# A change to a kernel

A Trainium2 kernel in raw Bass. Each change is traced through the code before it is run; then its result is given, and at the end why.

## The inputs

From the reference program:

~~~python
D_MODEL = 1024
BATCH = 1
SEQ = 512
DEPTH = 1
DEC_BATCH = 8
DEC_SEQ = 1
PAST_LEN = 2048
PAGE_SIZE = 128
HEAD_DIM = 64
D_MIX = D_MODEL
GROUP_W = D_MIX // 4
C_CONV = GROUP_W
H_NSA = GROUP_W // HEAD_DIM
H_MOBA = GROUP_W // HEAD_DIM
C_POOL = GROUP_W
CONV_W = 31
L_CMP = 32
CMP_STRIDE = 16
L_SEL = 64
N_SEL = 16
WINDOW = 512
MOBA_BLOCK = 256
MOBA_TOPK = 3
POOL_WINDOWS = (2, 4, 8, 16)
POOL_GROUPS = len(POOL_WINDOWS)
POOL_GW = C_POOL // POOL_GROUPS
POOL_MAX = max(POOL_WINDOWS)
D_FF = 4 * D_MODEL
ALPHA = (2 * DEPTH) ** 0.25
BETA = (8 * DEPTH) ** -0.25
LN_EPS = 1e-5
Q_CHUNK = 64
WIN_QBLOCK = 128
ATTN_SCALE = HEAD_DIM ** -0.5
N_CONV_IN = 2 * C_CONV
N_NSA_Q = H_NSA * HEAD_DIM
N_NSA_KV = 6 * HEAD_DIM
N_NSA_G = 3 * H_NSA
N_MOBA_IN = 3 * H_MOBA * HEAD_DIM
N_POOL_IN = C_POOL
N_IN = N_CONV_IN + N_NSA_Q + N_NSA_KV + N_NSA_G + N_MOBA_IN + N_POOL_IN
IN_SPLITS = tuple(int(s) for s in np.cumsum([N_CONV_IN, N_NSA_Q, N_NSA_KV, N_NSA_G, N_MOBA_IN]))
~~~

The reference program's inputs, by name, type and shape:

~~~text
x_prompt: float32 [1, 512, 1024]
x_sample: float32 [8, 1, 1024]
cache_moba_kv: float32 [1, 160, 128, 2, 4, 64]
cache_nsa_kv: float32 [1, 160, 128, 4, 64]
state_nsa_win: float32 [1, 8, 512, 2, 64]
state_conv: float32 [1, 8, 30, 256]
state_pool: float32 [1, 8, 15, 256]
page_table: int32 [8, 16]
w_in: float32 [1, 1024, 2188]
conv_dw: float32 [1, 31, 256]
conv_dw_b: float32 [1, 256]
conv_ln_g: float32 [1, 256]
conv_ln_b: float32 [1, 256]
conv_pw: float32 [1, 256, 256]
nsa_cmp_pos: float32 [1, 2, 32, 64]
nsa_cmp_w1: float32 [1, 2, 2048, 64]
nsa_cmp_w2: float32 [1, 2, 64, 64]
pool_w: float32 [1, 4, 64, 64]
pool_scale: float32 [1, 256]
w_out: float32 [1, 1024, 1024]
ln1_g: float32 [1, 1024]
ln1_b: float32 [1, 1024]
w_up: float32 [1, 1024, 4096]
w_down: float32 [1, 4096, 1024]
ln2_g: float32 [1, 1024]
ln2_b: float32 [1, 1024]
~~~

## The kernel

This version passes the check below. Parts that the changes do not touch are left out, as marked.

~~~python
import concourse.bass as bass
from concourse import mybir
from contextlib import ExitStack
import numpy as np
F32 = mybir.dt.float32
F32R = mybir.dt.float32r
BF16 = mybir.dt.bfloat16
I32 = mybir.dt.int32
ALU = mybir.AluOpType
ACT = mybir.ActivationFunctionType
AX = mybir.AxisListType
P = 128
D = 1024
KT = D // P
T, B = 512, 8
NT = T + B
HALF = NT // 2
NX = NT + 2
H, HD = 4, 64
PAGE, PAGES = 128, 16
NPOOL = 160
NCHUNK = 128
NCMP = NCHUNK - 1
NCMP_P = T // 16 - 1
NSELB = 33
CW = 31
ALPHA = 2.0 ** 0.25
EPS = 1e-5
NEG = -1e30
FF = 4 * D
NG = 4
QT = T // P
S_CMP, S_Q, S_KSEL, S_KWIN, S_V, S_GATE, S_CA, S_CG, S_PO, S_MQ, S_MK, S_MV = 0, 1, 3, 4, 5, 6, 7, 9, 11, 13, 15, 17
NSLOT = 19
PANEL_SLOT = [S_CA, S_CG, S_CMP, S_Q, S_Q + 1, S_CA + 1, S_CG + 1, S_PO, S_PO + 1, S_MQ, S_MQ + 1,
              S_KSEL, S_V, S_MK, S_MK + 1, S_MV, S_MV + 1]
NSA_PANEL = 5
N_IN_PANELS = len(PANEL_SLOT)
NGATE, GW = 12, 32
ROW_SLOTS = [(S_GATE, S_KSEL, S_V, S_KWIN), (S_Q, S_Q + 1, S_MQ, S_MQ + 1), (S_MK, S_MK + 1, S_MV, S_MV + 1)]
MIX_SLOT = [S_CA, S_CA + 1, S_Q, S_Q + 1, S_MQ, S_MQ + 1, S_PO, S_PO + 1]
MIX_ORDER = [0, 1, 6, 7, 2, 3, 4, 5]
OUT0 = N_IN_PANELS
FFN = []
# ... lines 45 to 47 left out
N_PANELS = FF0 + len(FFN)
NRAW, NW = 3, 2
NCONSTS = 7
C_ID, C_MASK, C_COVER, C_DELTA, C_HM, C_INVC, C_INVW, C_PICK, C_GSUM, C_HM4 = 0, 128, 318, 351, 359, 363, 395, 397, 413, 425
NCONST = 429
M_ID, M_CAUS, M_CMP = 0, 128, 256
V_DW, V_DWB, V_CG, V_CB, V_PS, V_G1, V_B1, V_G2, V_B2, V_POS, V_W2, V_PW, V_PO = (
    0, 62, 64, 66, 68, 70, 78, 86, 94, 102, 134, 198, 710)
NVEC = 966
ROWS = [r for _i in range(QT) for r in [("cmp", 0, _i)] + [(_k, _t, _i) for _k in ("sel", "win") for _t in range(2)]]
NR0 = len(ROWS)
ROWS += [("moba", _t, _i) for _i in reversed(range(QT)) for _t in range(2)]
NR = len(ROWS)
COLS = [c for _t in range(2) for c in [("cmp", _t, 0)] + [(_k, _t, _j) for _k in ("sel", "win") for _j in range(QT)]]
COLS += [("moba", _t, _j) for _t in range(2) for _j in range(QT)]
NC = len(COLS)
OUTS_OF = [("nsa", 0), ("nsa", 1), ("moba", 0), ("moba", 1)]
BRANCH = {"cmp": 0, "sel": 1, "win": 2, "moba": 3}
def out_of(n):
    kind, t, j = COLS[n]
    return OUTS_OF.index(("moba" if kind == "moba" else "nsa", t))
COL_FIRST = [n == 0 or out_of(n) != out_of(n - 1) for n in range(NC)]
COL_LAST = [n == NC - 1 or out_of(n) != out_of(n + 1) for n in range(NC)]
MU = B * 4
MB = MU // 2
def col_banks(n):
    return (0, 3) if COLS[n][0] == "moba" and n % 2 else (4, 5)
ATT_PANEL = 13
ROW_PIECES = (4, 9, 9, 6)
MB1, PAIR_T = 10, 10.5
SELV_POOL = (1, 3, 5)
NCN = sum(c[0] != "moba" for c in COLS)
ALONE = CW
TAPS = [(k, 0) for k in range(ALONE)]
for _q in range(CW):
    TAPS += [(ALONE + _q, 0)] * (ALONE + _q < CW) + [(_q, 1)]
TAPS_BEHIND = {1: 6, 2: 6, 3: 6, 4: 6, 5: 7, 6: 8, 7: 8, 8: 8, 9: 7}
PIECES = 4
def timeline():
# ... lines 87 to 89 left out
    def panel(i, mid=()):
        out = []
        ahead = 2 if i >= OUT0 else 1
        if i + ahead < N_PANELS and i + ahead != OUT0:
            out.append(("split", i + ahead))
        if i + NRAW + ahead - 1 < N_PANELS and (i >= OUT0 or i + NRAW < OUT0):
            out.append(("load_panel", i + NRAW + ahead - 1))
        out.append(("mm", i))
        out += list(mid)
        out.append(("evac", i))
        return out
    def spread(atoms, extras):
        out = []
        n = len(atoms)
        for q, s in enumerate(atoms):
            out.append(s)
            out += [e for e in extras[q * len(extras) // n:(q + 1) * len(extras) // n] if e]
        return out
    def pieces(i, first, n, extras):
        out = [s for s in panel(i) if s[0] not in ("mm", "evac")]
        atoms = [s for q in range(n) for s in (("mm", i, q, n), ("row", first + q))]
        if i == ATT_PANEL:
            r = [s for s in atoms if s[0] == "row"]
            m = [("mm", i, q, KT) for q in range(KT)]
            return (out + m[:1] + [("kv", B)] + m[1:3] + [("csc", 0)] + m[3:4] + [("zcols", 0)] + m[4:6] + r[:1] + m[6:7] + r[1:2] + m[7:8]
                    + [("evac", i)] + extras + r[2:])
        if i == N_IN_PANELS - 1:
            atoms = [s for q in range(n) for s in (("mm", i, q, n + 2), ("row", first + q))]
            return out + spread(atoms, extras) + [("lse", 0), ("lse", 1)] + [("mm", i, q, n + 2) for q in (n, n + 1)] + [("evac", i)]
        return out + spread(atoms[:-1] + [("evac", i), atoms[-1]], extras)
    def merged(*streams):
        steps = [s for stream in streams for s in stream]
        return [s for _, s in sorted(steps, key=lambda p: p[0])]
# ... lines 123 to 125 left out
    M = lambda lo, hi: [s for g in range(lo, hi) for s in (("mu", g), None, ("mt", g), None, ("mp", g), None)]
# ... lines 127 to 182 left out
            tl += [("cpw", 0), ("load_lo", 0)]
    rows = []
    head = [(0, ("out_z", 0)), (0, ("prep", 0)), (0.3, ("zrow", 2)), (0.5, ("vrow", 0)), (0.6, ("vrow", 1)),
            (2.5, ("lset", 0)), (2.6, ("lset", 1)), (3.3, ("own", 0)), (7.7, ("own", 1)), (12.1, ("own", 2)), (3.4, ("msplit", 0)), (7.8, ("msplit", 1))]
    units = []
    for g in range(MB1, MB):
        at_ = 1 + PAIR_T * (g - MB1)
        units += [(at_, ("mu", g)), (at_ + 3, ("mt", g)), (at_ + 4.5, ("mp", g))]
        units += [(at_, ("selv", k)) for k in range(6 * (g - MB1), 6 * (g - MB1 + 1)) if k < 4 * B]
    end = 1 + PAIR_T * (MB - MB1)
# ... lines 193 to 209 left out
    last = [(end, ("statm", 0)), (end + 0.1, ("combm", 0)), (end + 6.5, ("combe", 1)), (end + 8, ("combm", 1)), (end + 9.5, ("combm", 2)), (end + 12, ("backm", 0)), (end + 15.5, ("mpv", 0)), (end + 19, ("finm", 0)),
            (end + 25, ("msplit", 6)), (end + 25, ("msplit", 7))]
    tl += merged(head, rows, units, join, cols, last)
    def tail(n, m):
        out = {1: [("xsum", n)]}.get(m, [])
        out = out + [("pre", n, k) for k in {2: (3, 4), 3: (5,), 4: (6, 7)}.get(m, ())]
        return out + [("xs", n, k) for k in {2: (0,), 3: (1, 2), 4: (3, 4), 5: (5,), 6: (6,), 7: (7,)}.get(m, ())]
# ... lines 217 to 220 left out
        step = panel(i, [("smean", 1)] if k == 2 else [])
# ... lines 222 to 231 left out
TL = timeline()
Y_POOL_SUB = (3, 4, 5, 6, 7)
Y_ORDER = range(KT)
ACC = []
# ... lines 236 to 242 left out
NACC1 = ACC.index(("mm", OUT0))
NACC0 = ACC.index(("mm", ATT_PANEL))
NACCF = ACC.index(("mm", FF0))
PAIR = [1 if NACC0 <= n < NACC1 else (n + (n < NACC0)) % 2 if n < NACCF else (0, 1, 3)[(n - NACCF) % 3] for n in range(len(ACC))]
ACC_NO = {k: n for n, k in enumerate(ACC)}
def split_no(n):
    return PIECES + n
def reader(key):
    kind, n = key
    if kind == "mm":
        return int(n >= OUT0)
    return {"pool": 0, "gate": 0, "cmean": 1, "cvar": 0, "cpw": 0}[kind]
def nread(key):
    r = reader(key)
    return sum(reader(k) == r for k in ACC[:ACC_NO[key] + 1])
USES = [[], [], [], []]
for _s in TL:
    _k, _n = _s[:2]
    _banks = {"csc": (0,), "ctr": (1,), "cimp": (0, 1), "win": (0, 1), "mp": (1,), "mt": (1,), "stat": (2,), "backa": (2,), "st": (2,), "fina": (2,),
              "statm": (0, 1, 2), "backm": (2,), "mpv": (1, 2), "finm": (1,)}.get(_k, ())
    if _k in ("zrow", "vrow"):
        _banks = (_n % 2,)
    if _k == "mu":
        _banks = (0,)
    if _k == "lset":
        _banks = (2 + _n,)
    for _b in _banks:
        USES[_b].append(_s)
def nth(bank, step):
    return USES[bank].index(step)
def build(nc, a, o):
    ctx = ExitStack()
    with ctx:
        def sem(name):
            return ctx.enter_context(nc.semaphore(name))
        at = [16512]
        def place(name, shape, dt=F32, offset=None):
            size = 4
            for s in shape[1:]:
                size *= s
            if offset is None:
                offset = at[0]
                at[0] += (size + 31) // 32 * 32
            return nc.alloc_sbuf_tensor_at(name, shape, dt, offset=offset)
        o_xres = at[0]
        xres = place("xres", [P, KT, NT])
        o_op = at[0]
# ... lines 290 to 297 left out
        o_a = at[0]
        w1 = place("w1", [P, 16, P])
# ... lines 300 to 303 left out
        winK = place("winK", [P, B, 256], F32, o_a)
        winV = place("winV", [P, B, 4, HD], F32, o_a + 8192)
        PT = place("PT", [P, 2, 2, T], F32, o_a + 16384)
        moba_hi = place("moba_hi", [P, 2, 4, 512], F32, o_a + 24576)
        moba_ring = [moba_lo[:, 0], moba_lo[:, 1], moba_hi[:, 0], moba_hi[:, 1]]
        selV = [place(f"selV{b}", [P, PAGES, HD], F32, o_raw + ((OUT0 + b) % NRAW if b < NRAW else b) * PAGES * HD * 4 if b < B - 1 else o_op + (KT + 6) * NT * 4) for b in range(B)]
        WB = place("WB", [B, 11, P], F32, o_op + 2 * NT * 4)
# ... lines 311 to 321 left out
        def centred(eng, n, k):
            if k < 3:
                eng.wait_ge(ln_d, 3 * n + k + 1)
            else:
                read(eng, ("mm", (OUT0, N_PANELS - KT)[n] + k))
# ... lines 327 to 330 left out
        def wslot(i):
            return i % NW if i < OUT0 else (i - OUT0) % (NW + 1)
        def wtiles(two, third, i):
            return third[:, :, :] if wslot(i) == NW else two[:, wslot(i)]
        def wuser(i):
            return max([m for m in range(i) if wslot(m) == wslot(i)], default=None)
# ... lines 337 to 343 left out
        OM = place("OM", [P, MB, HD], F32, o_a)
# ... lines 345 to 351 left out
        cst = place("cst", [P, NCONST])
        o_vec = at[0]
        vec = place("vec", [P, NVEC])
        nmR = place("nmR", [P, QT, 16], F32, o_vec + (V_PW + 2) * 4)
        lR = place("lR", [P, QT, 16], F32, o_vec + (V_PW + 2) * 4 + 256)
        pick = place("pick", [P, 16], F32R, o_vec + (V_PW + 2) * 4 + 512)
        QNa = place("QNa", [P, B, 32])
        QNb = place("QNb", [P, B, 32])
        QM = place("QM", [P, 2, B, 36])
        vc = place("vc", [P, B, HD])
# ... lines 362 to 366 left out
        own = place("own", [P, 256], F32, o_hu)
# ... lines 368 to 399 left out
        nmC, lC = st[:, 192:194], st[:, 194:196]
        g0 = st[:, 196:198]
        ident = cst[:, C_ID:C_ID + P]
        masks = cst[:, C_MASK:C_COVER].bitcast(BF16)
        shift = place("shift", [P, 2, T], F32R, o_op + (KT + 2) * NT * 4 + 4096)
        mblk = lambda v, k: v.rearrange("p (b s) -> p s b", s=2)[:, k, :]
        stats = [[nmS[:, :, p] for p in range(4)], [nmS[:, :, p] for p in range(4, 8)],
                 [lS[:, :, p] for p in range(4)], [lS[:, :, p] for p in range(4, 8)], [nmW, lW]]
        statsm = [[mblk(v, k) for k in range(2)] for v in (nmM, gM, lM)]
        assert at[0] <= 229344, at[0]
        psum = ctx.enter_context(nc.psum_tensor("psum", [P, 8, 512], F32))
        def acc(key):
            p = PAIR[ACC_NO[key]]
            return psum[:, 2 * p:2 * p + 2, :]
        def read(eng, key):
            eng.wait_ge(acc_read[reader(key)], nread(key))
        def bank_read(eng, k, step):
            eng.wait_ge(bfree[k], nth(k, step) + 1)
        raw_in = [sem(f"raw_in{i}") for i in range(NRAW)]
        xk_in = [sem(f"x_in{k}") for k in range(KT)]
        x_in, small_in, w1_in, ids_in = sem("x_in"), sem("small_in"), sem("w1_in"), sem("ids_in")
        nsa_in = [sem(f"nsa_in{i}") for i in range(2)]
        moba_in = [sem(f"moba_in{i}") for i in range(4)]
        win_in, state_in = sem("win_in"), sem("state_in")
        selv_in = [sem(f"selv_in{b}") for b in range(B)]
        out_state, out_z, out_y, out_early, out_conv, out_rows = (
            sem("out_state"), sem("out_z"), sem("out_y"), sem("out_early"), sem("out_conv"), sem("out_rows"))
        xh_done, xl_done = sem("xh_done"), sem("xl_done")
        h_done, l_done, mm_done = sem("h_done"), sem("l_done"), sem("mm_done")
# ... lines 429 to 439 left out
        qk_done, max_done, exp_done, sum_done, ln_done, x_done, xt_mm, xth_done, cq_done, cexp_done, pv_done, o_done, pick_done = (
            sem("qk_done"), sem("max_done"), sem("exp_done"), sem("sum_done"), sem("log_done"), sem("shift_done"), sem("shift_t"),
            sem("shift_h"), sem("cq_done"), sem("cexp_done"), sem("pv_done"), sem("o_done"), sem("pick_done"))
# ... lines 443 to 445 left out
        bfree = [sem(f"bank_free{k}") for k in range(4)]
# ... lines 447 to 466 left out
        def _(sp_):
            def load_panel(i):
                if i >= NRAW:
                    sp_.wait_ge(l_done, split_no(i - NRAW))
                if OUT0 <= i < OUT0 + NRAW:
                    sp_.wait_ge(spv_mm, i - OUT0 + 1)
                dst = raw[:, i % NRAW, :]
                sp_.dma_start(dst, a["panels"][i]).then_inc(raw_in[i % NRAW], 16)
            def pages(first, n):
                return nc.values_load_multi_w_load_instructions(
                    page_ids[0:1, first:first + n], [mybir.EngineType.SP])[1]
            def load_unit(q):
                for p, v in enumerate(pages(q * 4, 4)):
                    sp_.dma_start(moba_ring[q % 4][:, p, :],
                                  a["moba_pages"][bass.ds(v, 1)].rearrange("a p n -> (a p) n")).then_inc(moba_in[q % 4], 16)
            for kind, n, *part in TL:
# ... lines 483 to 510 left out
                elif kind == "load_post":
                    sp_.wait_ge(ssel_mm, B)
                    sp_.wait_ge(kc_done, B + 1)
                    sp_.dma_start(winK[:, :, :], a["winK"]).then_inc(win_in, 16)
                    sp_.dma_start(winV[:, :, :, :], a["winV"]).then_inc(win_in, 16)
                    load_unit(2)
                    load_unit(3)
# ... lines 518 to 527 left out
                elif kind == "load_lo":
                    sp_.wait_ge(conv_done, 1)
                    sp_.wait_ge(vtap, len(TAPS))
                    sp_.wait_ge(cpw_mm, 2)
                    sp_.wait_ge(pool_mm, 2)
                    sp_.wait_ge(out_conv, 16 * 3)
                    load_unit(0)
                    load_unit(1)
                elif kind == "out_z":
# ... lines 537 to 548 left out
                elif kind == "selv" and n // 4 not in SELV_POOL:
                    if n == 0:
                        sp_.wait_ge(mm_done, N_IN_PANELS)
                    for p, v in enumerate(pages(4 * n, 4), 4 * n):
                        sp_.dma_start(selV[p // PAGES][:, p % PAGES, :],
# ... lines 554 to 570 left out
        def _(pe):
            mm = nc.tensor.matmul
            def acc_wait(key):
                n = ACC_NO[key]
                last = [m for m in range(n) if PAIR[m] == PAIR[n]]
                if last:
                    read(pe, ACC[last[-1]])
                if n == NACCF + 2:
                    pe.wait_ge(ln_var, 1)
                if n >= NACC1 and n < NACC1 + 2:
                    for k in range(4):
                        pe.wait_ge(bfree[k], len(USES[k]))
            def gate(g):
                if g == 0:
                    pe.wait_ge(gate_in, 16)
                for hf in range(2):
                    for j in range(4):
                        k = 4 * g + j
                        if hf == 0:
                            pe.wait_ge(xk_in[k], 16)
                        last = mm(acc(("gate", 1))[32 * j:32 * j + 32, hf, 0:HALF], wgate[:, k * GW:(k + 1) * GW],
                                  xres[:, k, hf * HALF:(hf + 1) * HALF], start=(g == 0), stop=(g == 1), skip_group_check=True)
                if g == 1:
                    last.then_inc(gate_mm, 1)
# ... lines 595 to 631 left out
            def compress(rhs, n, halves=range(2)):
                for kv in halves:
                    for r in range(8):
                        last = mm(psum[:, 4, kv * 256:kv * 256 + n], w1[:, kv * 8 + r, :], rhs(kv, r),
                                  start=(r == 0), stop=(r == 7))
                if kv:
                    last.then_inc(cmp_mm, 1)
            def cmp_kv(idx, n):
                pe.wait_ge(hid_done, idx + 1)
                if idx:
                    pe.wait_ge(kc_done, idx)
                mm(psum[0:HD, 5, 0:n], vec[0:HD, V_W2:V_W2 + HD], hu[0:HD, 0, 0:n], start=True, stop=True)
                mm(psum[0:n, 5, 256:256 + HD], hu[HD:P, 0, 0:n], vec[HD:P, V_W2:V_W2 + HD], start=True, stop=True).then_inc(kv_mm, 1)
            def sel_scores(b):
                if b >= 2:
                    pe.wait_ge(ssel_sub, b - 1)
                for j in range(4):
                    half, pg = j // 2, j % 2
                    last = mm(psum[32 * j:32 * j + 32, 6 + b % 2, :], (QNa, QNb)[half][:, b, :],
                              nsa_ring[:, b % 2, pg * 8:pg * 8 + 8, P:192], start=True, stop=True, skip_group_check=True)
                last.then_inc(ssel_mm, 1)
            def row(n):
                kind, t, i = ROWS[n]
                b = 4 + 2 * (n % 2)
                if n >= 2:
                    pe.wait_ge(exp_done, n - 1)
                elif n == 0:
                    pe.wait_ge(gate_t, 1)
                    pe.wait_ge(vn_done, 1)
                if kind == "cmp":
                    for s in range(2):
                        for e in range(2):
                            base = HD * e
                            mm(psum[:, b + e, s * NCMP_P:(s + 1) * NCMP_P], zT[base:base + HD, S_Q + s, i * P:(i + 1) * P],
                               kcp[base:base + HD, 0:NCMP_P], start=True, stop=False, skip_group_check=True)
                        for e in range(2):
                            last = mm(psum[:, b + e, s * NCMP_P:(s + 1) * NCMP_P], masks[:, M_ID:M_ID + P],
                                      masks[:, M_CMP + i * NCMP_P:M_CMP + (i + 1) * NCMP_P], start=False, stop=True, skip_group_check=True)
                else:
                    m = P * (i + 1)
                    sq, sk = {"sel": (S_Q, S_KSEL), "win": (S_Q, S_KWIN), "moba": (S_MQ, S_MK + t)}[kind]
                    for e in range(2):
                        base = HD * e
                        mm(psum[:, b + e, 0:m], zT[base:base + HD, sq + t, i * P:(i + 1) * P], zT[base:base + HD, sk, 0:m],
                           start=True, stop=False, skip_group_check=True)
                    for e in range(2):
                        last = mm(psum[:, b + e, m - P:m], masks[:, M_ID:M_ID + P], masks[:, M_CAUS:M_CAUS + P],
                                  start=False, stop=True, skip_group_check=True)
                last.then_inc(qk_done, 1)
            def col(n):
                kind, t, j = COLS[n]
                first = min(m for m in range(NC) if COLS[m][0] == "moba" and m % 2)
                if n > first:
                    pe.wait_ge(cexp_done, n - 1)
                elif n == first:
                    pe.wait_ge(fin_o, 1)
                    bank_read(pe, 0, ("statm", 0))
                elif n:
                    pe.wait_ge(cexp_done, n)
                else:
                    pe.wait_ge(exp_done, NR)
                    bank_read(pe, 2, ("lset", 0))
                    pe.wait_ge(pick_done, 1)
                if kind == "moba" and (t, j) == (0, 0):
                    bank_read(pe, 3, ("lset", 1))
                lo = 0 if kind == "cmp" else j * P
                keys = NCMP_P if kind == "cmp" else P
                out = [psum[0:keys, bk, 0:T - lo] for bk in col_banks(n)]
                sq, sk = {"cmp": (S_Q, 0), "sel": (S_Q, S_KSEL), "win": (S_Q, S_KWIN), "moba": (S_MQ, S_MK + t)}[kind]
                for e in range(2):
                    base = HD * e
                    k = kcp[base:base + HD, 0:NCMP_P] if kind == "cmp" else zT[base:base + HD, sk, lo:lo + P]
                    mm(out[e], k, zT[base:base + HD, sq + t, lo:T], start=True, stop=False, skip_group_check=True)
                for e in range(2):
                    r = (0 if kind == "moba" else H * BRANCH[kind]) + 2 * t + e
                    mm(out[e], pick[:, r:r + 1].to_broadcast([P, keys]), shift[:, int(kind == "moba"), lo:T],
                       start=False, stop=False, skip_group_check=True)
                for e in range(2):
                    if kind == "cmp":
                        for i in range(QT):
                            last = mm(out[e][:, i * P:(i + 1) * P], masks[:, M_CMP + i * NCMP_P:M_CMP + (i + 1) * NCMP_P],
                                      masks[:, M_ID:M_ID + P], start=False, stop=True, skip_group_check=True)
                    else:
                        last = mm(out[e][:, 0:P], masks[:, M_CAUS:M_CAUS + P], masks[:, M_ID:M_ID + P],
                                  start=False, stop=True, skip_group_check=True)
                last.then_inc(cq_done, 1)
            def pv(n):
                kind, t, j = COLS[n]
                pe.wait_ge(cexp_done, n + 1)
                if kind == "moba" and COL_FIRST[n]:
                    bank_read(pe, t, ("vrow", t))
                if COL_FIRST[n] and out_of(n) >= 2:
                    pe.wait_ge(o_done, out_of(n) - 1)
                lo = 0 if kind == "cmp" else j * P
                keys = NCMP_P if kind == "cmp" else P
                for e in range(2):
                    base = HD * e
                    if kind == "cmp":
                        v = vcp[0:keys, :]
                    else:
                        src, off = {"sel": (0, 0), "win": (0, HD), "moba": (1 + t, base)}[kind]
                        v = Vn[:, src, j, off:off + HD]
                    last = mm(psum[base:base + HD, 6 + t, lo:T], v, PT[0:keys, n % 2, e, 0:T - lo],
                              start=COL_FIRST[n], stop=COL_LAST[n], skip_group_check=True)
                last.then_inc(pv_done, 1)
            def bank(k, step):
                n = nth(k, step)
                if n:
                    pe.wait_ge(bfree[k], n)
                else:
                    read(pe, ACC[max(m for m in range(NACC1) if PAIR[m] == k // 2)])
# ... lines 743 to 745 left out
            for step in TL:
# ... lines 747 to 792 left out
                elif kind == "row":
                    row(n)
                elif kind == "lset":
                    bank(2 + n, step)
                    pe.wait_ge(x_done, n + 1)
                    lo, hi = ((0, NGATE), (NGATE, 16))[n]
                    for i in range(QT):
                        last = nc.tensor.transpose(psum[0:hi - lo, 2 + n, i * P:(i + 1) * P], nmR[:, i, lo:hi], ident)
                    last.then_inc(xt_mm, 1)
                elif kind == "cq":
                    col(n)
# ... lines 804 to 812 left out
                elif kind in ("cmean", "cvar"):
                    acc_wait(step)
                    if kind == "cmean":
                        pe.wait_ge(conv_done, 1)
                        pe.wait_ge(vtap, len(TAPS))
                    else:
                        pe.wait_ge(csq_done, 1)
# ... lines 820 to 930 left out
                elif kind == "spv":
                    b = n
                    if b == 0:
                        pe.wait_ge(bfree[3], len(USES[3]))
                        mm(psum[:, 3, :], zeros[:, :], Psel[:, 0, :], start=True, stop=False, skip_group_check=True)
                    pe.wait_ge(selv_in[b], 16 * PAGES)
                    out = [psum[32 * j:32 * j + H, 3, b * HD:(b + 1) * HD] for j in range(4)]
                    V = selV[b]
# ... lines 939 to 944 left out
                    mm(out[0], wnew[:, 0, b, :], zs[:, 2, 0:HD], start=False, stop=False, skip_group_check=True)
                    mm(out[1], wnew[:, 2, b, :], zs[:, 2, HD:P], start=False, stop=(b == B - 1), skip_group_check=True).then_inc(spv_mm, 1)
                elif kind == "fina":
                    bank(2, step)
# ... lines 949 to 1003 left out
        def _(act):
            fn = nc.scalar.activation
            steps = [0]
            def chain(ins):
                steps[0] += 1
                ins.then_inc(ach, 1)
                act.wait_ge(ach, steps[0])
            def zview(ap):
                return ap.rearrange("p (a b) -> p a b", a=2)
            up_no = 0
            for step in TL:
# ... lines 1015 to 1083 left out
                elif kind == "zrow":
                    act.wait_ge(zr_mm, n + 1)
                    if n == 0:
                        fn(zs[:, 0, 0:NGATE], psum[0:B, 0, 0:NGATE], ACT.Copy)
                        fn(zs[:, 1:4, :], psum[0:B, 0, P:512].rearrange("p (a b) -> p a b", a=3), ACT.Copy).then_inc(bfree[0], 1)
                    else:
                        fn(zs[:, 4 * n:4 * n + 4, :], psum[0:B, n % 2, :].rearrange("p (a b) -> p a b", a=4), ACT.Copy).then_inc(bfree[n % 2], 1)
                elif kind == "vrow":
                    act.wait_ge(zc_mm, n + 3)
                    fn(Vn[:, n + 1, :, :], psum[:, n % 2, :].rearrange("p (a b) -> p a b", a=QT), ACT.Copy).then_inc(bfree[n % 2], 1)
                elif kind == "row":
                    rkind, t, i = ROWS[n]
# ... lines 1096 to 1103 left out
                elif kind == "lse":
                    lo, hi = ((0, NGATE), (NGATE, 16))[n]
                    act.wait_ge(sum_done, n + 1)
                    fn(lR[:, :, lo:hi], lR[:, :, lo:hi], ACT.Ln).then_inc(ln_done, 1)
                elif kind == "lset":
                    lo, hi = ((0, NGATE), (NGATE, 16))[n]
                    act.wait_ge(xt_mm, n + 1)
                    if n == 0:
                        act.wait_ge(pick_done, 1)
                    fn(shift[0:hi - lo, n, :], psum[0:hi - lo, 2 + n, :], ACT.Copy).then_inc(xth_done, 1)
                elif kind == "cq":
                    ckind, t, j = COLS[n]
                    act.wait_ge(cq_done, n + 1)
# ... lines 1117 to 1119 left out
                    if col_banks(n) == (4, 5):
                        fn(PT[0:keys, n % 2, :, 0:m], psum[0:keys, 4:6, 0:m], ACT.Exp).then_inc(cexp_done, 1)
                    else:
                        fn(PT[0:keys, n % 2, 0, 0:m], psum[0:keys, col_banks(n)[0], 0:m], ACT.Exp)
                        fn(PT[0:keys, n % 2, 1, 0:m], psum[0:keys, col_banks(n)[1], 0:m], ACT.Exp).then_inc(cexp_done, 1)
                elif kind == "ao":
                    key, t = OUTS_OF[n]
                    act.wait_ge(pv_done, max(q for q in range(NC) if out_of(q) == n) + 1)
                    fn(zT[:, (S_Q if key == "nsa" else S_MQ) + t, 0:T], psum[:, 6 + t, :], ACT.Copy).then_inc(o_done, 1)
                elif kind == "pool":
                    act.wait_ge(pool_mm, n + 1)
                    act.wait_ge(out_early, 32)
                    fn(zview(zT[:, S_PO + n, :]), acc(step)[:, :, 0:HALF], ACT.Copy, scale=vec[:, V_PS + n:V_PS + n + 1]).then_inc(acc_read[0], 1)
                elif kind == "cmean":
                    read(act, step)
# ... lines 1135 to 1247 left out
            def chain(ins):
                steps[0] += 1
                ins.then_inc(pch, 1)
                pool.wait_ge(pch, steps[0])
# ... lines 1252 to 1267 left out
                    def double(dst, src, w):
                        copy(dst[:, 0:w], src[:, 0:w])
                        chain(tt(dst[:, w:T], src[:, w:T], src[:, 0:T - w], ALU.add))
# ... lines 1271 to 1340 left out
        def _(dve):
            tt, ts, stt, red = nc.vector.tensor_tensor, nc.vector.tensor_scalar, nc.vector.scalar_tensor_tensor, nc.vector.tensor_reduce
            steps = [0]
            def chain(ins):
                steps[0] += 1
                ins.then_inc(vch, 1)
                dve.wait_ge(vch, steps[0])
            def zview(ap):
                return ap.rearrange("p (a b) -> p a b", a=2)
            def spread(ap, m):
                return ap.unsqueeze(len(ap.shape)).to_broadcast(list(ap.shape) + [m])
            def spread_at(ap, axis, m):
                shape = list(ap.shape)
                return ap.unsqueeze(axis).to_broadcast(shape[:axis] + [m] + shape[axis:])
            up_no = hid_no = 0
            taps = 0
            for step in TL:
# ... lines 1358 to 1447 left out
                elif kind == "row":
# ... lines 1449 to 1453 left out
                    if rkind == "cmp":
                        nm = nmR[:, i, 0:H]
                        s = psum[:, b:b + 2, 0:2 * NCMP_P].rearrange("p e (s c) -> p e s c", s=2)
                        chain(red(nm.rearrange("p (s e) -> p e s", e=2), s, AX.X, ALU.max, negate=True))
                        ts(nm, nm, 1e20, None, ALU.min).then_inc(max_done, 1)
                    else:
                        c = H * BRANCH[rkind] + 2 * t
                        red(nmR[:, i, c:c + 2], psum[:, b:b + 2, 0:P * (i + 1)], AX.X, ALU.max, negate=True).then_inc(max_done, 1)
                elif kind == "prep":
                    dve.wait_ge(mm_done, N_IN_PANELS)
                    nc.vector.tensor_copy(pick[:, :], cst[:, C_PICK:C_PICK + 16])
                    ts(shift[:, :, :].rearrange("p a b -> p (a b)"), spread(cst[:, C_PICK], 2 * T), 0.0, None, ALU.mult).then_inc(pick_done, 1)
                elif kind == "lse":
                    lo, hi = ((0, NGATE), (NGATE, 16))[n]
                    L = lR[:, :, lo:hi]
# ... lines 1469 to 1473 left out
                    else:
                        ts(L, L, 1e-30, None, ALU.max).then_inc(sum_done, 1)
                    dve.wait_ge(ln_done, n + 1)
                    tt(nmR[:, :, lo:hi], nmR[:, :, lo:hi], L, ALU.subtract).then_inc(x_done, 1)
                elif kind == "lset":
                    lo, hi = ((0, NGATE), (NGATE, 16))[n]
                    dve.wait_ge(xth_done, n + 1)
                    tt(shift[32:32 + hi - lo, n, :], psum[0:hi - lo, 2 + n, :], shift[0:hi - lo, n, :].bitcast(F32), ALU.subtract).then_inc(bfree[2 + n], 1)
                elif kind == "cmean":
                    dve.wait_ge(cm_mm, 1)
                    for t in range(2):
# ... lines 1485 to 1495 left out
                elif kind == "csc":
                    dve.wait_ge(csc_mm, 1)
                    s = psum[:, 0, 0:2 * P].rearrange("p (c x) -> p c x", c=2)[:, :, 0:NCMP]
                    chain(red(nmC, s, AX.X, ALU.max, negate=True))
                    tt(Pc[:, :, 0:NCMP], s, spread(nmC, NCMP), ALU.add).then_inc(bfree[0], 1)
                    dve.wait_ge(csc_exp, 1)
                    chain(red(lC, Pc[:, :, 0:NCMP], AX.X, ALU.add))
                    chain(nc.vector.reciprocal(lC, lC))
                    tt(Pc[:, :, 0:NCMP], Pc[:, :, 0:NCMP], spread(lC, NCMP), ALU.mult).then_inc(csc_done, 1)
                elif kind == "ctr":
                    dve.wait_ge(ctr_mm, 1)
# ... lines 1507 to 1558 left out
                elif kind == "stat":
                    NM, LL = eb[:, 0], eb[:, 1]
# ... lines 1561 to 1576 left out
                elif kind == "statm":
                    NM, LL = eb[:, 0], eb[:, 1]
# ... lines 1579 to 1586 left out
                elif kind == "own":
                    NM, LL = eb[:, 0], eb[:, 1]
# ... lines 1589 to 1600 left out
                elif kind in ("comba", "combm"):
                    NM, LL, E = eb[:, 0], eb[:, 1], eb[:, 2]
# ... lines 1603 to 1800 left out
def layouts(x):
# ... lines 1802 to 1815 left out
    def panel(w, rows, c):
        return w[rows][:, c].reshape(KT, P, len(c)).transpose(1, 0, 2)
# ... lines 1818 to 1820 left out
    for kind, g, n in FFN:
# ... lines 1822 to 1834 left out
    w1 = x["nsa_cmp_w1"][0].reshape(2, 2, 8, 2, HD, HD).transpose(3, 4, 0, 2, 1, 5)
    w1d = np.stack([w1[:, :, 0], w1[:, :, 1, :, ::-1]], 2).reshape(P, 16, P)
    vec = np.zeros((P, NVEC), np.float32)
    def put(at, v, rows=slice(0, P)):
        v = np.asarray(v).reshape(v.shape[0], -1)
        vec[rows, at:at + v.shape[1]] = v
# ... lines 1841 to 1854 left out
        lo = HD * (g % 2)
        put(V_PO + g // 2 * P + lo, x["pool_w"][0, g], slice(lo, lo + HD))
    def rows(v):
        v = np.pad(v, ((0, 0), (0, 1), (0, 0)))
        return f(v.transpose(2, 0, 1).reshape(2, P, B, v.shape[1]).transpose(1, 0, 2, 3))
    cst = np.zeros((P, NCONST), np.float32)
    p_ = np.arange(P)
    cst[:, C_ID:C_ID + P] = np.eye(P)
    last = 16 * np.arange(NCMP_P) + 31
    masks = [np.eye(P), np.where(p_[None, :] <= p_[:, None], 0.0, NEG)]
    masks += [np.where(last[None, :] <= (i * P + p_)[:, None], 0.0, NEG) for i in range(QT)]
    high = (np.concatenate(masks, 1).astype(np.float32).view(np.uint32) >> 16).astype(np.uint16)
    cst[:, C_MASK:C_COVER] = np.ascontiguousarray(high).view(np.float32)
    for j in range(4):
        cst[32 * j + np.arange(NGATE), C_GSUM + np.arange(NGATE)] = 1.0
    for row in range(16):
        cst[[row, 32 + row], C_PICK + row] = 1.0
    j, s = np.arange(NCMP)[:, None], np.arange(NSELB)[None, :]
    cst[0:NCMP, C_COVER:C_COVER + NSELB] = (j * 16 < (s + 1) * 64) & (j * 16 + 32 > s * 64)
    cst[0:B, C_DELTA:C_DELTA + B] = np.eye(B)
# ... lines 1875 to 1881 left out
    return {
# ... lines 1883 to 1889 left out
        "state_convT": rows(x["state_conv"][0]),
        "state_poolT": rows(x["state_pool"][0]),
        "page_table": f(x["page_table"].reshape(1, B * PAGES).astype(np.int32)),
        "w1": f(w1d), "vecs": vec, "consts": cst,
    }
OUTS = {"y": (P, KT, NT), "z_cmp": (P, NT), "z_ksel": (HD, NT), "z_kwin": (HD, NT), "z_v": (P, NT), "z_moba": (P, 4, NT),
        "win_sample": (B, T, P), "conv_prompt": (P, 2, CW - 1), "conv_sample": (P, 2, B, CW),
        "pool_prompt": (P, 2, 15), "pool_sample": (P, 2, B, 16)}
def kernel(**inputs):
# ... lines 1899 to 1903 left out
    a = {k[3:]: nc.dram_tensor(k, v.shape, mybir.dt.from_np(v.dtype), kind="ExternalInput").ap() for k, v in arrays.items()}
    o = {k: nc.dram_tensor("out_" + k, s, F32, kind="ExternalOutput").ap() for k, s in OUTS.items()}
# ... lines 1906 to 1923 left out
~~~

## The check

Each version is built for the chip and then run in the instruction-level simulator with its race detector on. The run must end, and the outputs must be finite and agree with the reference within bounds. A version can fail by a data race, a semaphore race, a deadlock, NaN or inf, wrong values, a read of memory that it has not written, or a refusal by the build. The simulator fills memory that was never written with NaN and refuses most reads of bytes that still belong to an earlier tile. The race detector takes semaphore waits and drains, with what follows from them, as order. Queue order serves between TensorE's matmuls and transposes, except in the row-tile case below; on another engine it does not order a compute instruction's write after an earlier compute instruction's read, whatever the distance. It also counts as data races, when nothing orders them, two engines on one PSUM bank and 32-partition quadrant, reads included; two matmuls from different row tiles of one tiling mode into one bank and quadrant; and two Pool instructions in which different Q7 cores both read or both write the same 16 partitions, the cores being counted from each operand's start partition. A wait on an engine's compute instruction covers its earlier compute instructions. Most reads of SBUF or PSUM bytes last written under another tensor's name are refused, padding included.

## Change 1, to the kernel above

~~~diff
--- before.py
+++ after.py
@@ -48,9 +48,10 @@
 N_PANELS = FF0 + len(FFN)
 NRAW, NW = 3, 2
 NCONSTS = 7
-C_ID, C_MASK, C_COVER, C_DELTA, C_HM, C_INVC, C_INVW, C_PICK, C_GSUM, C_HM4 = 0, 128, 318, 351, 359, 363, 395, 397, 413, 425
-NCONST = 429
-M_ID, M_CAUS, M_CMP = 0, 128, 256
+C_ID, C_COVER, C_DELTA, C_HM, C_INVC, C_INVW, C_PICK, C_GSUM, C_HM4 = 0, 128, 161, 169, 173, 205, 207, 223, 235
+NCONST = 239
+M_ID, M_ROW, M_COL, M_CMP = 0, HD, HD + 2 * P, HD + 4 * P
+NMASK = (M_CMP + T) // 2
 V_DW, V_DWB, V_CG, V_CB, V_PS, V_G1, V_B1, V_G2, V_B2, V_POS, V_W2, V_PW, V_PO = (
     0, 62, 64, 66, 68, 70, 78, 86, 94, 102, 134, 198, 710)
 NVEC = 966
@@ -183,7 +184,7 @@
             tl += [("cpw", 0), ("load_lo", 0)]
     rows = []
     head = [(0, ("out_z", 0)), (0, ("prep", 0)), (0.3, ("zrow", 2)), (0.5, ("vrow", 0)), (0.6, ("vrow", 1)),
-            (2.5, ("lset", 0)), (2.6, ("lset", 1)), (3.3, ("own", 0)), (7.7, ("own", 1)), (12.1, ("own", 2)), (3.4, ("msplit", 0)), (7.8, ("msplit", 1))]
+            (2.5, ("lset", 0)), (3.3, ("own", 0)), (7.7, ("own", 1)), (12.1, ("own", 2)), (3.4, ("msplit", 0)), (7.8, ("msplit", 1))]
     units = []
     for g in range(MB1, MB):
         at_ = 1 + PAIR_T * (g - MB1)
@@ -265,7 +266,7 @@
     if _k == "mu":
         _banks = (0,)
     if _k == "lset":
-        _banks = (2 + _n,)
+        _banks = (2,)
     for _b in _banks:
         USES[_b].append(_s)
 def nth(bank, step):
@@ -355,6 +356,8 @@
         nmR = place("nmR", [P, QT, 16], F32, o_vec + (V_PW + 2) * 4)
         lR = place("lR", [P, QT, 16], F32, o_vec + (V_PW + 2) * 4 + 256)
         pick = place("pick", [P, 16], F32R, o_vec + (V_PW + 2) * 4 + 512)
+        mask_words = place("mask_words", [P, NMASK], F32, o_vec + (V_PW + 146) * 4)
+        assert V_PW + 146 + NMASK <= NVEC
         QNa = place("QNa", [P, B, 32])
         QNb = place("QNb", [P, B, 32])
         QM = place("QM", [P, 2, B, 36])
@@ -400,8 +403,8 @@
         nmC, lC = st[:, 192:194], st[:, 194:196]
         g0 = st[:, 196:198]
         ident = cst[:, C_ID:C_ID + P]
-        masks = cst[:, C_MASK:C_COVER].bitcast(BF16)
-        shift = place("shift", [P, 2, T], F32R, o_op + (KT + 2) * NT * 4 + 4096)
+        masks = mask_words[:, :].bitcast(BF16)
+        shift = place("shift", [P, T], F32R, o_op + (KT + 2) * NT * 4 + 4096)
         mblk = lambda v, k: v.rearrange("p (b s) -> p s b", s=2)[:, k, :]
         stats = [[nmS[:, :, p] for p in range(4)], [nmS[:, :, p] for p in range(4, 8)],
                  [lS[:, :, p] for p in range(4)], [lS[:, :, p] for p in range(4, 8)], [nmW, lW]]
@@ -420,7 +423,7 @@
         x_in, small_in, w1_in, ids_in = sem("x_in"), sem("small_in"), sem("w1_in"), sem("ids_in")
         nsa_in = [sem(f"nsa_in{i}") for i in range(2)]
         moba_in = [sem(f"moba_in{i}") for i in range(4)]
-        win_in, state_in = sem("win_in"), sem("state_in")
+        win_in, state_in, masks_in = sem("win_in"), sem("state_in"), sem("masks_in")
         selv_in = [sem(f"selv_in{b}") for b in range(B)]
         out_state, out_z, out_y, out_early, out_conv, out_rows = (
             sem("out_state"), sem("out_z"), sem("out_y"), sem("out_early"), sem("out_conv"), sem("out_rows"))
@@ -530,6 +533,7 @@
                     sp_.wait_ge(vtap, len(TAPS))
                     sp_.wait_ge(cpw_mm, 2)
                     sp_.wait_ge(pool_mm, 2)
+                    sp_.dma_start(mask_words[:, :], a["masks"]).then_inc(masks_in, 16)
                     sp_.wait_ge(out_conv, 16 * 3)
                     load_unit(0)
                     load_unit(1)
@@ -578,7 +582,7 @@
                 if n == NACCF + 2:
                     pe.wait_ge(ln_var, 1)
                 if n >= NACC1 and n < NACC1 + 2:
-                    for k in range(4):
+                    for k in range(3):
                         pe.wait_ge(bfree[k], len(USES[k]))
             def gate(g):
                 if g == 0:
@@ -658,6 +662,7 @@
                 elif n == 0:
                     pe.wait_ge(gate_t, 1)
                     pe.wait_ge(vn_done, 1)
+                    pe.wait_ge(masks_in, 16)
                 if kind == "cmp":
                     for s in range(2):
                         for e in range(2):
@@ -665,8 +670,9 @@
                             mm(psum[:, b + e, s * NCMP_P:(s + 1) * NCMP_P], zT[base:base + HD, S_Q + s, i * P:(i + 1) * P],
                                kcp[base:base + HD, 0:NCMP_P], start=True, stop=False, skip_group_check=True)
                         for e in range(2):
-                            last = mm(psum[:, b + e, s * NCMP_P:(s + 1) * NCMP_P], masks[:, M_ID:M_ID + P],
-                                      masks[:, M_CMP + i * NCMP_P:M_CMP + (i + 1) * NCMP_P], start=False, stop=True, skip_group_check=True)
+                            half = slice(HD * e, HD * e + HD)
+                            last = mm(psum[:, b + e, s * NCMP_P:(s + 1) * NCMP_P], masks[half, M_CMP + i * P:M_CMP + (i + 1) * P],
+                                      masks[half, M_ID:M_ID + NCMP_P], start=False, stop=True, skip_group_check=True)
                 else:
                     m = P * (i + 1)
                     sq, sk = {"sel": (S_Q, S_KSEL), "win": (S_Q, S_KWIN), "moba": (S_MQ, S_MK + t)}[kind]
@@ -674,9 +680,11 @@
                         base = HD * e
                         mm(psum[:, b + e, 0:m], zT[base:base + HD, sq + t, i * P:(i + 1) * P], zT[base:base + HD, sk, 0:m],
                            start=True, stop=False, skip_group_check=True)
-                    for e in range(2):
-                        last = mm(psum[:, b + e, m - P:m], masks[:, M_ID:M_ID + P], masks[:, M_CAUS:M_CAUS + P],
-                                  start=False, stop=True, skip_group_check=True)
+                    for k in range(2):
+                        for e in range(2):
+                            half = slice(HD * e, HD * e + HD)
+                            last = mm(psum[:, b + e, m - P + HD * k:m - P + HD * k + HD], masks[half, M_ROW + k * P:M_ROW + (k + 1) * P],
+                                      masks[half, M_ID:M_ID + HD], start=False, stop=True, skip_group_check=True)
                 last.then_inc(qk_done, 1)
             def col(n):
                 kind, t, j = COLS[n]
@@ -692,8 +700,6 @@
                     pe.wait_ge(exp_done, NR)
                     bank_read(pe, 2, ("lset", 0))
                     pe.wait_ge(pick_done, 1)
-                if kind == "moba" and (t, j) == (0, 0):
-                    bank_read(pe, 3, ("lset", 1))
                 lo = 0 if kind == "cmp" else j * P
                 keys = NCMP_P if kind == "cmp" else P
                 out = [psum[0:keys, bk, 0:T - lo] for bk in col_banks(n)]
@@ -703,17 +709,19 @@
                     k = kcp[base:base + HD, 0:NCMP_P] if kind == "cmp" else zT[base:base + HD, sk, lo:lo + P]
                     mm(out[e], k, zT[base:base + HD, sq + t, lo:T], start=True, stop=False, skip_group_check=True)
                 for e in range(2):
-                    r = (0 if kind == "moba" else H * BRANCH[kind]) + 2 * t + e
-                    mm(out[e], pick[:, r:r + 1].to_broadcast([P, keys]), shift[:, int(kind == "moba"), lo:T],
-                       start=False, stop=False, skip_group_check=True)
-                for e in range(2):
-                    if kind == "cmp":
-                        for i in range(QT):
-                            last = mm(out[e][:, i * P:(i + 1) * P], masks[:, M_CMP + i * NCMP_P:M_CMP + (i + 1) * NCMP_P],
-                                      masks[:, M_ID:M_ID + P], start=False, stop=True, skip_group_check=True)
-                    else:
-                        last = mm(out[e][:, 0:P], masks[:, M_CAUS:M_CAUS + P], masks[:, M_ID:M_ID + P],
-                                  start=False, stop=True, skip_group_check=True)
+                    r = H * BRANCH[kind] + 2 * t + e
+                    half = slice(HD * e, HD * e + HD)
+                    mm(out[e], pick[half, r:r + 1].to_broadcast([HD, keys]), shift[half, lo:T], start=False, stop=False, skip_group_check=True)
+                if kind == "cmp":
+                    for e in range(2):
+                        half = slice(HD * e, HD * e + HD)
+                        last = mm(out[e], masks[half, M_ID:M_ID + NCMP_P], masks[half, M_CMP:M_CMP + T], start=False, stop=True, skip_group_check=True)
+                else:
+                    for k in range(2):
+                        for e in range(2):
+                            half = slice(HD * e, HD * e + HD)
+                            last = mm(out[e][:, k * HD:(k + 1) * HD], masks[half, M_COL + k * P:M_COL + (k + 1) * P],
+                                      masks[half, M_ID:M_ID + HD], start=False, stop=True, skip_group_check=True)
                 last.then_inc(cq_done, 1)
             def pv(n):
                 kind, t, j = COLS[n]
@@ -793,11 +801,10 @@
                 elif kind == "row":
                     row(n)
                 elif kind == "lset":
-                    bank(2 + n, step)
-                    pe.wait_ge(x_done, n + 1)
-                    lo, hi = ((0, NGATE), (NGATE, 16))[n]
+                    bank(2, step)
+                    pe.wait_ge(x_done, 2)
                     for i in range(QT):
-                        last = nc.tensor.transpose(psum[0:hi - lo, 2 + n, i * P:(i + 1) * P], nmR[:, i, lo:hi], ident)
+                        last = nc.tensor.transpose(psum[:, 2, i * P:(i + 1) * P], nmR[:, i, :].unsqueeze(1).to_broadcast([P, 8, 16]), ident)
                     last.then_inc(xt_mm, 1)
                 elif kind == "cq":
                     col(n)
@@ -931,7 +938,7 @@
                 elif kind == "spv":
                     b = n
                     if b == 0:
-                        pe.wait_ge(bfree[3], len(USES[3]))
+                        read(pe, ACC[max(m for m in range(NACC1) if PAIR[m] == 1)])
                         mm(psum[:, 3, :], zeros[:, :], Psel[:, 0, :], start=True, stop=False, skip_group_check=True)
                     pe.wait_ge(selv_in[b], 16 * PAGES)
                     out = [psum[32 * j:32 * j + H, 3, b * HD:(b + 1) * HD] for j in range(4)]
@@ -1106,11 +1113,9 @@
                     act.wait_ge(sum_done, n + 1)
                     fn(lR[:, :, lo:hi], lR[:, :, lo:hi], ACT.Ln).then_inc(ln_done, 1)
                 elif kind == "lset":
-                    lo, hi = ((0, NGATE), (NGATE, 16))[n]
-                    act.wait_ge(xt_mm, n + 1)
-                    if n == 0:
-                        act.wait_ge(pick_done, 1)
-                    fn(shift[0:hi - lo, n, :], psum[0:hi - lo, 2 + n, :], ACT.Copy).then_inc(xth_done, 1)
+                    act.wait_ge(xt_mm, 1)
+                    act.wait_ge(mm_done, N_IN_PANELS)
+                    fn(shift[:, :], psum[:, 2, :], ACT.Copy).then_inc(xth_done, 1)
                 elif kind == "cq":
                     ckind, t, j = COLS[n]
                     act.wait_ge(cq_done, n + 1)
@@ -1461,8 +1466,7 @@
                         red(nmR[:, i, c:c + 2], psum[:, b:b + 2, 0:P * (i + 1)], AX.X, ALU.max, negate=True).then_inc(max_done, 1)
                 elif kind == "prep":
                     dve.wait_ge(mm_done, N_IN_PANELS)
-                    nc.vector.tensor_copy(pick[:, :], cst[:, C_PICK:C_PICK + 16])
-                    ts(shift[:, :, :].rearrange("p a b -> p (a b)"), spread(cst[:, C_PICK], 2 * T), 0.0, None, ALU.mult).then_inc(pick_done, 1)
+                    nc.vector.tensor_copy(pick[:, :], cst[:, C_PICK:C_PICK + 16]).then_inc(pick_done, 1)
                 elif kind == "lse":
                     lo, hi = ((0, NGATE), (NGATE, 16))[n]
                     L = lR[:, :, lo:hi]
@@ -1476,9 +1480,11 @@
                     dve.wait_ge(ln_done, n + 1)
                     tt(nmR[:, :, lo:hi], nmR[:, :, lo:hi], L, ALU.subtract).then_inc(x_done, 1)
                 elif kind == "lset":
-                    lo, hi = ((0, NGATE), (NGATE, 16))[n]
-                    dve.wait_ge(xth_done, n + 1)
-                    tt(shift[32:32 + hi - lo, n, :], psum[0:hi - lo, 2 + n, :], shift[0:hi - lo, n, :].bitcast(F32), ALU.subtract).then_inc(bfree[2 + n], 1)
+                    dve.wait_ge(xth_done, 1)
+                    for lo in (32, 96):
+                        low = slice(lo, lo + 32)
+                        last = tt(shift[low, :], psum[low, 2, :], shift[low, :].bitcast(F32), ALU.subtract)
+                    last.then_inc(bfree[2], 1)
                 elif kind == "cmean":
                     dve.wait_ge(cm_mm, 1)
                     for t in range(2):
@@ -1860,15 +1866,17 @@
     cst = np.zeros((P, NCONST), np.float32)
     p_ = np.arange(P)
     cst[:, C_ID:C_ID + P] = np.eye(P)
-    last = 16 * np.arange(NCMP_P) + 31
-    masks = [np.eye(P), np.where(p_[None, :] <= p_[:, None], 0.0, NEG)]
-    masks += [np.where(last[None, :] <= (i * P + p_)[:, None], 0.0, NEG) for i in range(QT)]
+    h_, q_ = np.arange(HD)[:, None], p_[None, :]
+    masks = [np.eye(HD)]
+    masks += [np.where(HD * k + h_ <= q_, 0.0, NEG) for k in range(2)]
+    masks += [np.where(q_ <= HD * k + h_, 0.0, NEG) for k in range(2)]
+    masks += [np.where((h_ >= NCMP_P) | (16 * h_ + 31 <= np.arange(T)[None, :]), 0.0, NEG)]
     high = (np.concatenate(masks, 1).astype(np.float32).view(np.uint32) >> 16).astype(np.uint16)
-    cst[:, C_MASK:C_COVER] = np.ascontiguousarray(high).view(np.float32)
+    mask_words = f(np.tile(high, (2, 1))).view(np.float32)
     for j in range(4):
         cst[32 * j + np.arange(NGATE), C_GSUM + np.arange(NGATE)] = 1.0
     for row in range(16):
-        cst[[row, 32 + row], C_PICK + row] = 1.0
+        cst[[row, 32 + row, HD + row, HD + 32 + row], C_PICK + row] = 1.0
     j, s = np.arange(NCMP)[:, None], np.arange(NSELB)[None, :]
     cst[0:NCMP, C_COVER:C_COVER + NSELB] = (j * 16 < (s + 1) * 64) & (j * 16 + 32 > s * 64)
     cst[0:B, C_DELTA:C_DELTA + B] = np.eye(B)
@@ -1890,7 +1898,7 @@
         "state_convT": rows(x["state_conv"][0]),
         "state_poolT": rows(x["state_pool"][0]),
         "page_table": f(x["page_table"].reshape(1, B * PAGES).astype(np.int32)),
-        "w1": f(w1d), "vecs": vec, "consts": cst,
+        "w1": f(w1d), "vecs": vec, "consts": cst, "masks": mask_words,
     }
 OUTS = {"y": (P, KT, NT), "z_cmp": (P, NT), "z_ksel": (HD, NT), "z_kwin": (HD, NT), "z_v": (P, NT), "z_moba": (P, 4, NT),
         "win_sample": (B, T, P), "conv_prompt": (P, 2, CW - 1), "conv_sample": (P, 2, B, CW),
~~~

### Trace

1. The hunks in order.
- Constants: mask columns leave `cst`, `NCONST` 429 to 239; new `M_ROW`, `M_COL`, `NMASK`, and a new value for `M_CMP`.
- Timeline: `("lset", 1)` goes. `USES`: lset uses bank 2 only.
- SBUF: `mask_words` overlays `vec`; `masks` is its BF16 view; `shift` becomes [P, T].
- Semaphore `masks_in`; a DMA in `load_lo`; a PE wait at row 0.
- `acc_wait` waits on three `bfree` semaphores.
- `row`, `col`: masks and shifts become K=64 matmuls per half.
- lset on PE, ACT and DVE; spv's first wait; prep loses the zero fill.
- `layouts`: new masks, pick ones on four row sets, new input `masks`.

2. Constant columns: ID 0+128, COVER 128+33=161, DELTA 161+8=169, HM 169+4=173, INVC 173+32=205, INVW 207, PICK 207+16=223, GSUM 223+12=235, HM4 235+4=239. Every old width is kept. Mask columns: ID 0..64, ROW 64..320, COL 320..576, CMP 576..1088; 1088/2 = 544 = `NMASK`. The host array is 64 + 2·128 + 2·128 + 512 = 1088 uint16, tiled to 128 rows and viewed as [128, 544] float32, the shape of `mask_words`. `f` is also applied to int32 page ids, so it evidently keeps dtypes; its definition is left out.

3. Which bytes does `mask_words` take? vec words 198+146 = 344 to 888. `pick` starts at 200+128 = 328 and holds 16, ending at 344, so there is no overlap with nmR, lR or pick. It covers most of V_PW (198..710) and the start of V_PO (710..888). The DMA follows `sp_.wait_ge(cpw_mm, 2)` and `sp_.wait_ge(pool_mm, 2)`, completions of the matmuls that use those weights. V_PS, the layer norm vectors and V_W2 all lie below 198. Whether another overlay sits there in lines 362 to 399 is left out. The bytes are written under the name that is read, and PE waits `masks_in` 16 before the first mask matmul; 16 is the full DMA count.

4. Can that wait deadlock? PE at row 0 needs SP to reach `load_lo`, which needs PE's cpw and all taps. The step follows cpw directly: `tl += [("cpw", 0), ("load_lo", 0)]`; its place in the loop is left out. nmR lies at vec word 200, inside V_PW, and the DVE row steps write it; cpw must read V_PW before that, so cpw and with it `load_lo` belong before row 0. `TAPS_BEHIND` sums to 6+6+6+6+7+8+8+8+7 = 62 = len(TAPS), all behind panels 1 to 9, before panel 13. The DMA is issued before the `out_conv` wait, so that wait adds nothing. No cycle is seen.

5. Row masks. For k, out[q, h] = sum over p of ROW_k[p, q]·I[p, h] = ROW_k[h, q], which is 0 if 64k+h <= q. The columns are m-128+64k+h, the diagonal block's keys. Correct for k=0 and k=1. cmp: out[q, c] = CMP[c, iP+q], with 16c+31 <= iP+q and c < 31. Correct for i=0 and i=3. The score matmul opens with start over all m columns and the mask adds where the bits are set. In cmp, s=1's start clears the bank's bits, but s=0's mask was already added, and the Trainium skill's PSUM page says a start clears bits, not data.

6. Row tiles: does a bank receive two? Head e uses partitions 64e..64e+63 for score and mask and writes bank b+e. So banks 4 and 6 get row tile 0, and 5 and 7 get row tile 1. In `col`, out[0] is bank 4 or 0 and out[1] is 5 or 3, with score, shift and mask all on half e. No bank mixes the two halves here.

7. Column masks: out[key, 64k+h] = COL_k[h, key], 0 if key <= 64k+h. Correct. cmp: out[c, q] = CMP[c, q] over 512 columns, one bank; 31 output partitions match `keys`.

8. Shift by transpose: the input is nmR[:, i, :] repeated 8 times, 128 columns, so PSUM partition p holds row p mod 16. ACT copies all 128 partitions rounded to F32R; DVE replaces 32..63 and 96..127 with the residual. For half 0, pick has ones at r and 32+r; for half 1 at 64+r and 96+r: high plus low in each. Partitions 16..31, 48..63 and so on are finite and meet zeros. r = 4·3+2t+e = 12..15 for moba matches the nmR columns. Every nmR column is written: ROWS covers all four kinds and all i; PE waits `x_done` 2.

9. Is the transpose operand legal? `in_` is [P, 8, 16] with a zero step, the output a flat [128, 128] and the identity [128, 128] fp32. Partitions come from dim 0 and later dims are element steps, so the hardware can address it. 3-D matmul operands are used already (`nsa_ring[:, b % 2, ...]`) and a stepped-0 stationary is used by pick. A strict shape check in the builder's transpose is unknown; it remains a residual risk.

10. Order around shift. The old zero fill on DVE waited `mm_done` for the op bytes; ACT now waits `mm_done` itself. The region 24896..26944 past o_op stays below selV[7] at 29120. DVE waits `xth_done` 1, then writes in place; both inputs and the output start at the same partition, one input in PSUM. The two subtracts touch disjoint partitions. `last.then_inc(bfree[2], 1)` covers both, and `col(0)` waits it through `bank_read(pe, 2, ("lset", 0))`. The moba columns come later on the same queue. ACT and DVE reads of bank 2 are ordered by `xth_done`.

11. Removing lset 1 from bank 3: who orders its next writers? spv now reads the last pair-1 accumulator before NACC1, which covers banks 2 and 3. Moba odd columns on bank 3 start after `fin_o`, behind spv's results. The output panels on pair 1 come after `pv` waited `cexp_done` for every column. No other step adds to USES[3], so waiting k in range(3) loses only a count that is now zero. USES[2] still holds one lset, so its counts keep their places. Left-out lines cannot be tested for a leftover `("lset", 1)` or `M_CAUS`.

12. pick: the copy increments `pick_done` itself and `col(0)` still waits it. ACT's dropped `pick_done` wait served only the zero fill. Closed.

13. No fault was found. The riskiest new access is the mask DMA over live weights, closed by the `cpw_mm` and `pool_mm` waits before it and `pe.wait_ge(masks_in, 16)` after it. The remaining doubt is the broadcast transpose operand and lines left out. The forecast is a pass.

Verdict before the run: it passes the check (chance of passing: 82 in 100).

### Result

The version was refused by the build.

~~~text
AssertionError: matmul: the stationary operand (lhsT) lowers to [[64, 128], [0, 8], [1, 16]], which must be a [K, M] pattern with exactly one free dimension (got 3 dims including the partition dim); slice or rearrange lhsT so its free dims merge (the compiler back end: "RHS AP can only have one free dimension")
  line 1914, in kernel: build(nc, a, o)
  line 574, in build: @block.tensor
  line 807, in _: last = nc.tensor.transpose(psum[:, 2, i * P:(i + 1) * P], nmR[:, i, :].unsqueeze(1).to_broadcast([P, 8, 16]), ident)
~~~

## Trying a fix

The message says that the stationary operand of the `transpose` in the PE `lset` step lowers to `[[64, 128], [0, 8], [1, 16]]`: 128 partitions at a row of 64 words, eight repeats of step 0, then 16 words. Those two free dims cannot merge into one. The trace's step 9 named this broadcast operand but left the builder's shape rule as a residual risk. The change set it off with `nmR[:, i, :].unsqueeze(1).to_broadcast([P, 8, 16])`. A repair has to fill all 128 partitions of bank 2 with finite rows, with `nmR` at 0, 32, 64 and 96, from one-dim operands. Storing `nmR` and `lR` side by side gives 32 adjacent words per `i`, in the same 512 bytes. Four 32-column transposes then fill the quadrants, without a copy or a new zero fill. The other printed new stationary operands have one free dim.

~~~diff
--- before.py
+++ after.py
@@ -354,6 +354,6 @@
         o_vec = at[0]
         vec = place("vec", [P, NVEC])
-        nmR = place("nmR", [P, QT, 16], F32, o_vec + (V_PW + 2) * 4)
-        lR = place("lR", [P, QT, 16], F32, o_vec + (V_PW + 2) * 4 + 256)
+        nmlR = place("nmlR", [P, QT, 32], F32, o_vec + (V_PW + 2) * 4)
+        nmR, lR = nmlR[:, :, 0:16], nmlR[:, :, 16:32]
         pick = place("pick", [P, 16], F32R, o_vec + (V_PW + 2) * 4 + 512)
         mask_words = place("mask_words", [P, NMASK], F32, o_vec + (V_PW + 146) * 4)
@@ -805,5 +805,6 @@
                     pe.wait_ge(x_done, 2)
                     for i in range(QT):
-                        last = nc.tensor.transpose(psum[:, 2, i * P:(i + 1) * P], nmR[:, i, :].unsqueeze(1).to_broadcast([P, 8, 16]), ident)
+                        for j in range(4):
+                            last = nc.tensor.transpose(psum[32 * j:32 * j + 32, 2, i * P:(i + 1) * P], nmlR[:, i, :], ident)
                     last.then_inc(xt_mm, 1)
                 elif kind == "cq":
~~~

Each stationary operand is now 32 adjacent words, and sixteen transposes write every partition and column of bank 2. `x_done` 2 also covers the logarithms in `lR`. They are finite, since `x` subtracts them, and meet zeros in `pick`. The overlay keeps its size. The risks are a left-out use that merges dims of `nmR` or `lR`, a transpose refused at a later quadrant, and a fault hidden behind the build error. A pass is still the likelier result. Chance of passing: 77 in 100.

The patched version was refused by the build.

~~~text
DOES NOT COMPILE: (Matmult: I-4230)Source Kernel "kernel:"File "kernel.py",line 808 [INTERNAL_ERROR] [NCC_IBIR151] PSUM partition on transpose matrix multiplication outputs must be 0, got partition 32 instead!
[cut]
~~~

### A second try, on top of the first

The run shows that the first fault is gone: the 32-word stationary operand is accepted, and the first patch fell short at its output. The message, cut at its end, names line 808, the patched `nc.tensor.transpose`. A float32 transpose's PSUM output must begin at partition 0, and `32 * j` gives 32 at `j` 1, as it would give 64 and 96 later. The old kernel's lset transposes all began at 0. The repair must still reach the upper quadrants, since the change reads the shift on both halves. A plain matmul computes the same values: `nmlR[:, i, :]` stationary against `ident` moving sums, over the 128 partitions, one value and zeros. `gate` and `sel_scores` already write plain matmuls at `32 * j`. A full-width transpose would instead need a 128-column copy and room for it.

~~~diff
--- before.py
+++ after.py
@@ -806,5 +806,6 @@
                     for i in range(QT):
                         for j in range(4):
-                            last = nc.tensor.transpose(psum[32 * j:32 * j + 32, 2, i * P:(i + 1) * P], nmlR[:, i, :], ident)
+                            last = mm(psum[32 * j:32 * j + 32, 2, i * P:(i + 1) * P], nmlR[:, i, :], ident,
+                                      start=True, stop=True, skip_group_check=True)
                     last.then_inc(xt_mm, 1)
                 elif kind == "cq":
~~~

A plain float32 matmul may write at partitions 32, 64 and 96, as printed lines do. Each start clears only bits in its own quadrant, so the columns written for an earlier `i` keep their data. All sixteen use 128 rows of the array, so no second row tile enters bank 2. The new risk is that one non-finite word would now spread over a row, but shifts up to about 1e20 and the logarithms are finite. A fault that the build refusals hid remains possible. Chance of passing: 80 in 100.

The patched version passed the check.

The pass confirms that adjacent 32-word stationary operands and plain matmuls into the four quadrants give a version that builds and agrees within the bounds; it was not run on a chip. Columns written for an earlier `i` keep their data not because the starts stay in their own quadrants, as the second try had it: a later start in the same quadrant clears their bits, but a start never clears data. The patch cures the fault. It gives up the four full-width transposes for sixteen matmuls, which multiply by `ident`. Another place is the DVE subtract in `lse`, which could write a widened copy. No run tested the shared `nmlR` layout alone.

## Why change 1 failed

One rule of the build decides the case, and the change broke it. The first message gives it: the stationary operand is a [K, M] pattern "with exactly one free dimension". A step of 0 over a run of 16 words cannot merge with that run into one step and count of 128.

A second rule, which the change kept and the first try broke, came to light in the tries: a float32 transpose's PSUM output must begin at partition 0. A plain float32 matmul is not held to that, as `gate` and `sel_scores` show.

Before the change both rules were met. `nmR[:, i, lo:hi]` was one contiguous run, and its output, `psum[0:hi - lo, 2 + n, i * P:(i + 1) * P]`, began at partition 0.

On a chip. The build refuses this version, so no program exists and nothing reaches a chip.

The trace in hindsight. Step 9 went wrong. It asked whether the operand is legal and leaned on "Partitions come from dim 0 and later dims are element steps, so the hardware can address it". That rule governs addressing, not how many free dimensions a stationary operand may have.

Its precedents did not fit. `nsa_ring[:, b % 2, pg * 8:pg * 8 + 8, P:192]` is the moving operand of its matmul. The stationary `pick[:, r:r + 1].to_broadcast([P, keys])` repeats one column, which is a single free dimension of step 0. Neither shows a stationary operand with two. Writing out the steps and counts of [P, 8, 16] and trying to merge them would have shown that two remain. The step did name the right line, but expected at most a shape check in the builder's transpose; the message comes from matmul's check of lhsT. Step 13 carried this on: it called the mask DMA the riskiest new access, found no fault and forecast a pass.

The first try mended the operand and moved the output to partitions 32, 64 and 96. Its forecast named a refusal there as a risk. The patched version keeps the operand and uses a plain matmul.

Step 10 writes selV[7] at 29120 past `o_op`: (8+6)·520·4 = 29120, which recounts correctly, as does shift's range 24896 to 26944.

To carry over. When a transpose or matmul is given a stationary operand that is broadcast or has several free dimensions, write its [step, count] pairs and merge them: outside the DoubleRow modes this builder accepts only one free dimension, so repeating a single column fits, while repeating a run of several columns does not. Then check where a float32 transpose's output begins in PSUM: it must be partition 0, which does not bind a plain float32 matmul.
